# A change to a kernel

A Trainium2 kernel in raw Bass. Each change is traced through the code before it is run; then its result is given, and at the end why.

## The inputs

From the reference program:

~~~python
D_MODEL = 1024
BATCH = 1
SEQ = 1024
DEPTH = 2
CTX_LEN = 256
GRID_W = 64
HEAD_DIM = 64
ROPE_BASE = 10000.0
EPS = 1e-6
NEG_INF = -1e30
ATTN_SCALE = HEAD_DIM ** -0.5
Q_BLOCK = 128
N_EVEN = (DEPTH + 1) // 2
N_ODD = DEPTH // 2
A_HEADS = 8
A_KV_HEADS = 2
A_GROUP = A_HEADS // A_KV_HEADS
WINDOW = 128
A_WIDTH = A_HEADS * HEAD_DIM
B_HEADS = 4
B_VDIM = 2 * HEAD_DIM
B_WIDTH = B_HEADS * B_VDIM
EVEN_SPLITS = (A_WIDTH, A_KV_HEADS * HEAD_DIM, A_KV_HEADS * HEAD_DIM, A_WIDTH,
               B_HEADS * 2 * HEAD_DIM, B_HEADS * 2 * HEAD_DIM, B_WIDTH, B_WIDTH)
EVEN_IN = sum(EVEN_SPLITS)
G_HEADS = 4
G_DK = (D_MODEL // 2) // G_HEADS
G_DV = D_MODEL // G_HEADS
G_RANK = 16
G_TAU = 16.0
G_CHUNK = 64
ODD_SPLITS = (G_HEADS * G_DK, G_HEADS * G_DK, G_HEADS * G_DV, G_HEADS * G_DV, G_RANK, G_RANK)
ODD_IN = sum(ODD_SPLITS)
DEPTH_2 = 1
CHUNK = 64
N_META = 16
POOL_GROUPS = 4
POOL_WINDOWS = (2, 4, 8, 16)
POOL_WIDTH = D_MODEL // 4
CONV_WIDTH = D_MODEL // 4
def setup_inputs(seed=0):
    out = dict(first_inputs(seed))
    for name, value in second_inputs(seed + 1).items():
        if name != "x":
            out[name + "_2"] = value
    return out
def setup_inputs(seed=0):
    import zlib
    import numpy as np
    out = dict(_drawn_inputs(seed))
    spreads = {}
    factors = {'a_q_norm': 8.0,
     'a_k_norm': 8.0,
     'a_sink': 8.0,
     'b_q_norm': 4.919,
     'b_k_norm': 5.105,
     'b_lambda_q1': 44.842,
     'b_lambda_k1': 4.551,
     'b_lambda_q2': 3.817,
     'b_lambda_k2': 2.972,
     'b_subln': 3.238,
     'gla_ba_f': 3.615,
     'gla_ba_b': 3.732,
     'norm1_g_2': 3.06,
     'pool_b_2': 23.271,
     'conv_b_2': 17.583,
     'conv_ln_g_2': 17.068,
     'conv_ln_b_2': 29.606,
     'router_g_b_2': 17.62,
     'router_e_b_2': 41.978,
     'final_g_2': 8.013,
     'norm2_g_2': 6.32}
    for name, (base, spread) in spreads.items():
        noise = np.random.default_rng([zlib.crc32(name.encode()), seed]).standard_normal(out[name].shape)
        drawn = base * np.exp(spread * noise) if base else spread * noise
        out[name] = jnp.asarray(drawn.astype(out[name].dtype))
    for name, factor in factors.items():
        out[name] = (out[name] * factor).astype(out[name].dtype)
    return out
~~~

## The kernel

This version passes the check below. Parts that the changes do not touch are left out, as marked.

~~~python
from contextlib import ExitStack
import itertools
import numpy as np
import concourse.bass as bass
from concourse import mybir
F32 = mybir.dt.float32
F32R = mybir.dt.float32r
BF16 = mybir.dt.bfloat16
ALU = mybir.AluOpType
ACT = mybir.ActivationFunctionType
AX = mybir.AxisListType.X
P = 128
D = 1024
KD = D // P
T = 1024
# ... lines 16 to 27 left out
GC = 64
GH, GDK, GDV = 4, 128, 256
# ... lines 30 to 52 left out
def shape_constants():
# ... lines 54 to 68 left out
    rows, cols = tok // 64, tok % 64
    ang = np.zeros((P, T), np.float32)
    for d in range(P):
        pos = rows if d % HD < 32 else cols
# ... lines 73 to 104 left out
ROUTE_WIDTHS = [("before", P), ("tile_end", 7), ("tile_at", 16), ("spare_off", 16), ("tile_no", 15), ("bound", NTILE + 1), ("column", P),
                ("token_hi", 2 * NTT), ("token_lo", 1), ("order", 4)]
# ... lines 107 to 127 left out
        self.eng, self.sem, self.n = eng, sem, 0
# ... lines 129 to 132 left out
def phase(nc, ctx):
    mine = []
    def sb(name, shape, dt=F32):
        return ctx.enter_context(nc.sbuf_tensor(f"{name}_{nc_tag(nc)}", shape, dt))
    def ps(name, shape, dt=F32):
        return ctx.enter_context(nc.psum_tensor(f"{name}_{nc_tag(nc)}", shape, dt))
    def sem(name):
        if not name.startswith("gp_"):
            mine.append(ctx.enter_context(nc.semaphore(f"{name}_{nc_tag(nc)}")))
            return mine[-1]
        return nc.alloc_semaphore(f"{name}_{nc_tag(nc)}")
# ... lines 144 to 167 left out
def setup_phase(nc, E, dram):
    with ExitStack() as ctx:
        sb, ps, sem = phase(nc, ctx)
# ... lines 171 to 176 left out
        sq = sb("squares", [P, 2, META + NT1])
# ... lines 178 to 186 left out
        def _(eng):
            eng.dma_start(E.par[:], dram["params"]).then_inc(par_in, 16)
            for i in range(0, KD, 2):
                eng.dma_start(tiles[:, i, :], dram["adaln_w0"][i][:, 0:2 * D]).then_inc(w_in[i], 16)
            eng.dma_start(E.con[:], dram["consts"]).then_inc(con_in, 16)
            for i in range(0, KD, 2):
                eng.dma_start(E.X[:, i, X0:X0 + NT1], dram["x0"][:, i, :]).then_inc(x_in[i], 16)
            eng.dma_start(E.mask32[:], dram["masks"]).then_inc(mask_in, 16)
        @block.scalar
        def _(eng):
            for i in range(1, KD, 2):
                eng.dma_start(tiles[:, i, :], dram["adaln_w0"][i][:, 0:2 * D]).then_inc(w_in[i], 16)
            eng.wait_ge(par_in, 16)
            eng.activation(sg[:], col(E.par, PARAM_AT, "cond"), ACT.Exp, scale=-1.0).then_inc(asteps, 1)
            eng.dma_start(E.X[:, :, 0:META], dram["meta"]).then_inc(meta_in, 16)
            for i in range(1, KD, 2):
                eng.dma_start(E.X[:, i, X0:X0 + NT1], dram["x0"][:, i, :]).then_inc(x_in[i], 16)
# ... lines 204 to 273 left out
class Weights:
    def __init__(self, nc, ctx, dram, ring=3, loaded=0):
        tag = nc_tag(nc)
        self.dram, self.ring, self.loaded = dram, ring, loaded
# ... lines 278 to 287 left out
class GlaFront:
    def __init__(self, nc, ctx, E):
        tag = nc_tag(nc)
        def sb(name, shape, dt=F32):
            return ctx.enter_context(nc.sbuf_tensor(f"{name}_{tag}", shape, dt))
        self.rank, self.wa = sb("rank", [RANK_ROWS, NT1], F32R), sb("wa", [RANK_ROWS, GH * GDK], F32R)
# ... lines 294 to 297 left out
        self.M2, self.A2, self.CUM2 = (at(2 * NT1 * i, 2 * NT1).rearrange("p (d n) -> p d n", d=2) for i in range(3))
# ... lines 299 to 301 left out
    def decay_sums(self, eng, g):
        M, CUM = self.M2[:, g % 2, :], self.CUM2[:, g % 2, :]
# ... lines 304 to 309 left out
    def decay_to_end(self, eng, g):
        M, CUM = self.M2[:, g % 2, :], self.CUM2[:, g % 2, :]
# ... lines 312 to 314 left out
    def exps(self, eng, chain, g):
        M, A, CUM = self.M2[:, g % 2, :], self.A2[:, g % 2, :], self.CUM2[:, g % 2, :]
        eng.activation(self.dec[:, g % 4, :], self.bl[:, g % 4, :], ACT.Exp, scale=GLA_SCALE)
        eng.activation(A[:, 0:T], CUM[:, 0:T], ACT.Exp, scale=GLA_SCALE)
        chain(eng.activation(M, M, ACT.Exp, scale=GLA_SCALE))
# ... lines 320 to 324 left out
def gemm_phase(nc, E, wts, jobs, feed, adaln=None, decay_rows=None, spill=None, restore=None, sums=False, branch=None, front=None):
    with ExitStack() as ctx:
        sb, ps, sem = phase(nc, ctx)
# ... lines 328 to 332 left out
        wdram, NSTG, stage, whi, wlo = wts.dram, wts.ring, wts.stage, wts.hi, wts.lo
        NA = 4 if "gate" in kinds else 2
# ... lines 335 to 347 left out
        if feed.norm is not None:
            rstd = feed.norm.sums_of
            ss_done, mean_ready, rstd_ready = sem("square_sums_done"), sem("square_mean_ready"), sem("norm_rstd_ready")
# ... lines 351 to 353 left out
        if sums:
            sq = sb("squares", [P, 3, 512])
# ... lines 356 to 375 left out
        if "rope" in kinds:
# ... lines 377 to 384 left out
            tab_in, xg_ready, aux_done, rope_done, ms_ready, rs_ready = (
# ... lines 386 to 388 left out
        if "gate" in kinds:
# ... lines 390 to 393 left out
            gate_in = [sem(f"gp_gate_loaded{i}") for i in range(4)]
# ... lines 395 to 428 left out
        if front is not None:
# ... lines 430 to 436 left out
            raw = [fr.A2[0:RANK_ROWS, 0, :], fr.CUM2[0:RANK_ROWS, 0, 0:GH * GDK]]
            raw_hi = [fr.A2[0:RANK_ROWS, 1, :], fr.CUM2[0:RANK_ROWS, 1, 0:GH * GDK]]
# ... lines 439 to 447 left out
        for i, j in enumerate(jobs):
            if j.kind == "gate":
# ... lines 450 to 492 left out
        def _(eng):
# ... lines 494 to 513 left out
            if adaln is not None:
# ... lines 515 to 517 left out
                for f in range(4 * KD):
                    if f >= 2:
                        eng.wait_ge(ring_used, 2 * (f - 1))
                    eng.dma_start(ring[:, f % 2, :], adaln["gate"][f] if f < KD else adaln["w"][f - KD]).then_inc(ring_in[f % 2], 16)
            if "gate" in kinds:
                for i, j in enumerate(jobs):
                    if j.kind == "gate":
                        for t, (off, w) in enumerate(j.tiles):
                            if i >= 2:
                                eng.wait_ge(free[(i - 2) % NA], free_before[i - 2] + t + 1)
                            eng.dma_start(gts[i % 2][t], halves(j.a.gates[:, off:off + w])).then_inc(gate_in[2 * (i % 2) + t], 16)
        @block.scalar
        def _(eng):
# ... lines 531 to 549 left out
            def roots(i):
                for t, (off, n) in enumerate(jobs[i].tiles):
# ... lines 552 to 555 left out
                    eng.activation(rs[:, 0:n], aux[0][:, 0:n], ACT.Ln, scale=1.0 / HD, bias=E.eps[:]).then_inc(ms_ready, 1)
                    eng.wait_ge(ms_ready, r + 1)
# ... lines 558 to 565 left out
            def mean_root(t):
                off, n = feed.tiles[t]
                eng.wait_ge(ss_done, t + 1)
# ... lines 569 to 584 left out
            def squares(i):
                for t, (off, n) in enumerate(jobs[i].tiles):
                    x = E.X[:, jobs[i].a.f, X0 + off:X0 + off + n]
                    eng.wait_ge(free[i % NA], free_before[i] + t + 1)
                    if i == 0:
                        eng.activation(E.sums[:, X0 + off:X0 + off + n], x, ACT.Square).then_inc(sq_ready, 1)
                    else:
                        if i >= 2:
                            eng.wait_ge(summed, tiles_before[i - 2] + t + 1)
                        eng.activation(sq[:, t, 0:n], x, ACT.Square).then_inc(sq_ready, 1)
# ... lines 595 to 619 left out
            for i, j in enumerate(jobs):
                if sums and i >= 1:
                    squares(i - 1)
# ... lines 623 to 630 left out
                if j.kind != "gate":
                    next_w(i)
                a = acc[i % NA]
                for t, (off, n) in enumerate(j.tiles):
# ... lines 635 to 666 left out
                    elif j.kind == "gate" and j.a.last:
                        eng.wait_ge(gated, 4 * j.a.f + 2 + t + 1)
                        eng.activation(halves(j.a.hi[:, j.a.f, off:off + n]), merged(t, n), ACT.Copy).then_inc(m_hi, 1)
                if j.kind == "gate":
# ... lines 671 to 698 left out
            if sums:
                squares(NJ - 1)
# ... lines 701 to 707 left out
        def _(eng):
# ... lines 709 to 900 left out
            def log_sigmoid_part(p):
                d, off, n = z_pieces[p]
                eng.wait_ge(ln_done, p + 1)
                eng.scalar_tensor_tensor(fr.M2[:, d, off:off + n], z_part[p % 2][:, 0:n], 0.0, fr.A2[:, d, off:off + n],
# ... lines 905 to 921 left out
            for i, j in enumerate(jobs):
                if last_job[j.w] == i and j.w + 2 < NW and j.kind != "gate":
# ... lines 924 to 929 left out
                for t, (off, n) in enumerate(j.tiles):
# ... lines 931 to 959 left out
                    elif j.kind == "gate":
                        q = order[i, t]
                        eng.wait_ge(mm, done(i, t))
                        eng.wait_ge(gate_in[2 * (i % 2) + t], 16 * (i // 2 + 1))
                        m, gate, x = merged(t, n), gts[i % 2][t], halves(src)
                        if j.a.first:
                            if q >= 6:
                                eng.wait_ge(m_lo, q // 6 * 2 - 2 + t + 1)
                            eng.tensor_tensor(m, x, gate, ALU.mult).then_inc(free[i % NA], 1)
                            eng.wait_ge(free[i % NA], free_before[i] + t + 1)
                        else:
# ... lines 971 to 973 left out
                            eng.tensor_tensor(halves(gtmp[:, 0:n]), x, gate, ALU.mult).then_inc(free[i % NA], 1)
                            eng.wait_ge(free[i % NA], free_before[i] + t + 1)
                            eng.tensor_tensor(m, m, halves(gtmp[:, 0:n]), ALU.add).then_inc(gated, 1)
                if j.kind == "gate" and j.a.last:
# ... lines 978 to 982 left out
                if last_job[j.w] == i and j.w + 2 < NW and j.kind == "gate":
# ... lines 984 to 1009 left out
        def _(eng):
# ... lines 1011 to 1045 left out
            if feed.norm is not None:
                for t, (off, n) in enumerate(feed.tiles):
                    eng.matmul(acc[1][:, t, 0:n], col(E.con, CONST_AT, "ones"), feed.norm.sums_of(off, n),
                               start=True, stop=True).then_inc(ss_done, 1)
# ... lines 1050 to 1113 left out
class Chunk:
    def __init__(self, q, k, v, gate, out, units, sinks=None, frow=None, vcols=None):
        self.q, self.k, self.v, self.gate, self.out, self.units = q, k, v, gate, out, units
        self.sinks, self.frow, self.vcols = sinks, frow, vcols
class ChunkInputs:
    def __init__(self, nc, ctx, NT, NK):
        tag = nc_tag(nc)
        self.qs, self.kh, self.kl = (ctx.enter_context(nc.sbuf_tensor(f"{n}_{tag}", [P, 2, m, NT], F32R))
                                     for n, m in (("q_stack", 2), ("k_hi", NK), ("k_lo", NK)))
        self.vraw = ctx.enter_context(nc.sbuf_tensor(f"v_raw_{tag}", [P, NT], F32))
        self.gate = ctx.enter_context(nc.sbuf_tensor(f"gate_{tag}", [P, 2, NT], F32))
        self.qk_in, self.gate_in = ([nc.alloc_semaphore(f"{n}_loaded{i}_{tag}") for i in range(2)] for n in ("qk", "gate"))
        self.v_in = nc.alloc_semaphore(f"v_loaded_{tag}")
# ... lines 1127 to 1137 left out
    def load_gate(self, ch, c):
        return self.gate[:, c % 2, :], ch.gate, self.gate_in[c % 2]
def attention_phase(nc, E, NT, chunks, mode, inputs, restore=()):
    diff, fox, sink = mode == "diff", mode == "fox", mode == "sink"
    with ExitStack() as ctx:
        sb, ps, sem = phase(nc, ctx)
# ... lines 1144 to 1146 left out
        qs, kh, kl, vraw, gate = inputs.qs, inputs.kh, inputs.kl, inputs.vraw, inputs.gate
        qk_in, v_in, gate_in = inputs.qk_in, inputs.v_in, inputs.gate_in
# ... lines 1149 to 1154 left out
        on = sb("o_n", [P, 4, 2, P])
# ... lines 1156 to 1170 left out
        ss_ready, ms_ready, root_ready = sem("o_square_ready"), sem("o_mean_ready"), sem("o_root_ready")
# ... lines 1172 to 1239 left out
        def _(eng):
            def gated(m):
# ... lines 1242 to 1244 left out
                if m == outs_before[c]:
                    eng.wait_ge(gate_in[c % 2], 16 * (c // 2 + 1))
                n = P * u.rows
                o = oT[:, c % 2, u.q0:u.q0 + n]
                eng.tensor_tensor(o, o, gate[:, c % 2, u.q0:u.q0 + n], ALU.mult).then_inc(out_ready, 1)
# ... lines 1250 to 1290 left out
        def _(eng):
# ... lines 1292 to 1309 left out
            def root(i):
# ... lines 1311 to 1323 left out
                eng.activation(r, r, ACT.Ln, scale=1.0 / P, bias=E.eps[:]).then_inc(ms_ready, 1)
                eng.wait_ge(ms_ready, i + 1)
# ... lines 1326 to 1563 left out
class Wide:
    def __init__(self, chunk, pair, side, qh, ql, blocks, pieces, out, gate=None, frow=None, sinks=None):
        self.chunk, self.pair, self.side, self.qh, self.ql = chunk, pair, side, qh, ql
        self.blocks, self.pieces, self.out, self.gate, self.frow, self.sinks = blocks, pieces, out, gate, frow, sinks
def wide_attention_phase(nc, E, NT, units, keys, values, sink, consts, into=None, ahead=(), early={}):
    with ExitStack() as ctx:
        sb, ps, sem = phase(nc, ctx)
# ... lines 1571 to 1574 left out
        VS, CS, R, QS = min(NV, 2), min(NCK, 3), 4 if sink else 2, 4
# ... lines 1576 to 1587 left out
        if sink:
            gate, sel_raw, sel = sb("gate", [64, 3, 512]), sb("select_raw", [P, P]), sb("select", [P, P], F32R)
            nsc, es = sb("neg_sink_raw", [P, 8]), sb("sink_exp", [P, 2, 4])
        SP = [ps(f"scores{i}", [P, 512]) for i in range(3)]
        ST = [ps(f"scores_t{i}", [P, 512]) for i in range(2)]
# ... lines 1593 to 1601 left out
        gate_in = [sem(f"gate_loaded{i}") for i in range(3)]
# ... lines 1603 to 1648 left out
        def _(eng):
# ... lines 1650 to 1679 left out
            def load_gate(n):
                if n >= 3:
                    eng.wait_ge(out_ready, n - 2)
                for i in range(NP):
                    eng.dma_start(part(gate[:, n % 3, :], i), units[n].gate[i]).then_inc(gate_in[n % 3], 16)
# ... lines 1685 to 1774 left out
        def _(eng):
# ... lines 1776 to 1803 left out
            def output(n):
# ... lines 1805 to 1818 left out
                eng.wait_ge(gate_in[s], 16 * NP * (n // 3 + 1))
                eng.tensor_tensor(o, o, gate[:, s, :], ALU.mult).then_inc(out_ready, 1)
# ... lines 1821 to 1881 left out
        def _(eng):
# ... lines 1883 to 1893 left out
            def pre(n, i):
# ... lines 1895 to 1904 left out
                s, c, cols = SP[p % 3], u.chunk % CS, slice(P * h, P * h + P)
                qx, kx = (qs, kh) if sink else (q2, kl)
                ins = eng.matmul(s[:, 0:k1 - k0], qx[:, n % QS, cols], kx[:, c, k0:k1], start=True, stop=True)
# ... lines 1908 to 1929 left out
                                   start=False, stop=False, skip_group_check=True)
                    else:
                        eng.matmul(s[:, c0:c0 + mw], E.mask[:, 0:P], E.mask[:, m0:m0 + mw], start=False, stop=False,
                                   skip_group_check=True)
                eng.matmul(s[:, c0:512], kl[:, c, tok:tok + P], q2[:, n % QS, c0:512], start=False, stop=True).then_inc(st_done, 1)
            def add_sinks(n):
                if n >= 2:
                    eng.wait_ge(o_read, n - 1)
                eng.matmul(O[n % 2][:], sel[:], q2[:, n % QS, :], start=True, stop=False, skip_group_check=True)
            def pv(n, b):
                u, q = units[n], blocks_before[n] + b
                tok, w, c0, _, _ = u.blocks[b]
                eng.wait_ge(exped, q + 1)
                if fox and b == 0 and n >= 2:
                    eng.wait_ge(o_read, n - 1)
                eng.matmul(O[n % 2][:, c0:512], v1[0:w, u.pair % VS, u.side, tok // P, :], pT[0:w, q % 3, c0:512],
                           start=fox and b == 0, stop=b == len(u.blocks) - 1, skip_group_check=True).then_inc(pv_done, 1)
            for g in range(NG):
                values_t(0, g)
            for i in range(len(units[0].pieces)):
                pre(0, i)
            if NU > 1:
                for i in range(len(units[1].pieces)):
                    pre(1, i)
            rows_t(0)
            if sink:
                eng.wait_ge(sel_ready, 1)
            eng.wait_ge(ones_set, 2)
            for n, u in enumerate(units):
                B = len(u.blocks)
                if n == first_of_pair[u.pair]:
                    eng.wait_ge(t_copied, t_no["v", u.pair, NG - 1] + 1)
                scores_t(n, 0)
                if sink:
                    add_sinks(n)
                for b in range(B):
                    if b + 1 < B:
                        scores_t(n, b + 1)
                    if b == 0:
                        for vg in values_at[n]:
                            values_t(*vg)
                        if n + 1 < NU:
                            rows_t(n + 1)
                    for i in pieces_at(n, b):
                        pre(n + 2, i)
                    pv(n, b)
def gla_phase(nc, E, dram, fr):
    with ExitStack() as ctx:
        sb, ps, sem = phase(nc, ctx)
        NB, NX, NCB, NCH = NT1 // P, T // P, CTX // P, NT1 // GC
        NS = NB - 1
        ST, OX = sb("states", [P, 2, NX, GDV]), sb("o_x", [P, 2, 2, T])
        RUN, k, vraw = fr.run, fr.k, fr.vraw
        q = sb("q", [P, T])
        gate = sb("gate", [P, 2, T])
        v = sb("v", [P, 2, NB, GDV])
        M2, A2, CUM2, dec, dec2 = fr.M2, fr.A2, fr.CUM2, fr.dec, fr.dec2
        QQ, KD = sb("q_decayed", [P, 2, 2, NX, 3, GC]), sb("k_decayed", [P, 2, 2, T])
        KC = sb("k_to_chunk_end", [P, 2, 2, NB, GC])
# ... lines 1989 to 1994 stand in the diff
        AB, OPB = [ps(f"state_att{i}", [P, 512]) for i in range(2)], [ps(f"o_p{i}", [P, 512]) for i in range(2)]
        (qk_in, v_in, z_done, z_read, ln_done, cum_done, e_done, k2_done, kq_done, t_done,
         t_copied, ds_done, state_done, att_done, att_read, att_ready, o_done, o_copied, sq_done, ss_done, ms_ready, rs_done,
         out_done, steps, asteps) = (sem(n) for n in (
             "qk_loaded", "v_loaded", "z_done", "z_read", "ln_done", "cum_done", "exps_done",
# ... lines 2000 to 2005 stand in the diff
        TG = NVG + 2 * NKG
        @block.sync
        def _(eng):
            eng.dma_start(q[:], dram["q"](0)).then_inc(qk_in, 16)
            for h in range(1, GH):
                eng.wait_ge(t_done, TG * (h - 1) + NVG)
                eng.dma_start(vraw[:], dram["v"](h)).then_inc(v_in, 16)
                eng.wait_ge(kq_done, 2 * h)
                eng.dma_start(k[:], dram["k"](h)).then_inc(qk_in, 16)
                eng.dma_start(q[:], dram["q"](h)).then_inc(qk_in, 16)
            eng.wait_ge(qk_in, 32 * GH - 16)
# ... lines 2017 to 2025 stand in the diff
                                  OX[:, h % 2, :, 512 * t:512 * t + 512]).then_inc(stored, 16)
            eng.wait_ge(stored, 32 * GH)
        @block.scalar
        def _(eng):
            chain = Chain(eng, asteps)
            def log1p(g):
                A = A2[:, g % 2, :]
                eng.wait_ge(z_done, g - 1)
                eng.wait_ge(kq_done, g - 1)
                chain(eng.activation(A, Z[:].rearrange("p b n -> p (b n)")[:, 0:NT1], ACT.Abs))
                chain(eng.activation(A, A, ACT.Exp, scale=-1.0))
                eng.activation(A, A, ACT.Ln, bias=1.0).then_inc(ln_done, 1)
            def exps(g):
                eng.wait_ge(cum_done, g - 1)
                fr.exps(eng, chain, g).then_inc(e_done, 1)
            def copy_group(h, i):
                eng.wait_ge(t_done, TG * h + i + 1)
                if i < NVG:
                    if i == 0 and h >= 2:
                        eng.wait_ge(o_done, NX * (h - 1))
                    ins = eng.activation(v[:, h % 2, 2 * i:2 * i + 2, :].rearrange("p b f -> p (b f)"), TR[:], ACT.Copy)
                else:
                    d, j = divmod(i - NVG, NKG)
                    nb = min(4, NB - 4 * j)
                    if i == NVG and h >= 1:
                        eng.wait_ge(state_done, 2 * NS * h)
                    ins = eng.activation(K2T[:, d, 4 * j:4 * j + nb, :].rearrange("p b f -> p (b f)"), TR[:, 0:nb * P], ACT.Copy)
                ins.then_inc(t_copied, 1)
            def out(h, p):
                n = h * NX + p
                eng.wait_ge(o_done, n + 1)
                if p == 0 and h >= 2:
                    eng.wait_ge(stored, 32 * (h - 1))
                eng.activation(OX[:, h % 2, :, p * P:(p + 1) * P],
                               OPB[n % 2][:, 0:256].rearrange("p (e c) -> p e c", e=2), ACT.Copy).then_inc(o_copied, 1)
            def squares(h, t):
# ... lines 2062 to 2069 stand in the diff
                if 2 * h + t:
                    eng.wait_ge(out_done, 2 * h + t)
                eng.activation(rs, Z[:, t, :], ACT.Ln, scale=1.0 / GDV, bias=E.eps[:]).then_inc(ms_ready, 1)
                eng.wait_ge(ms_ready, 2 * h + t + 1)
                eng.activation(rs, rs, ACT.Exp, scale=-0.5).then_inc(rs_done, 1)
            for i in range(TG):
                copy_group(0, i)
            for h in range(GH):
                more = h + 1 < GH
                if more:
                    log1p(2 * h + 2)
                    log1p(2 * h + 3)
                for p in range(NX):
                    if more:
                        copy_group(h + 1, p)
                    out(h, p)
                    if more and p == 1:
                        exps(2 * h + 2)
                    if more and p == 3:
                        exps(2 * h + 3)
                    if h >= 1 and p == 0:
                        squares(h - 1, 0)
# ... lines 2092 to 2104 stand in the diff
            chain = Chain(eng, steps)
            chain(eng.memset(AT[:], 0.0))
            def log_sigmoid(g):
                eng.wait_ge(ln_done, g - 1)
                eng.scalar_tensor_tensor(M2[:, g % 2, :], Z[:].rearrange("p b n -> p (b n)")[:, 0:NT1], 0.0,
                                         A2[:, g % 2, :], ALU.min, ALU.subtract).then_inc(z_read, 1)
                eng.wait_ge(z_read, g - 1)
            def sums(g):
                chain(fr.decay_sums(eng, g))
            def to_end(g):
                chain(fr.chunk_totals(eng, g))
                fr.decay_to_end(eng, g).then_inc(cum_done, 1)
            def halves(x):
                return x.rearrange("p (b j t) -> p b j t", j=2, t=GC)
            def chunk_decay(g, j):
                return dec[:, g % 4, :].rearrange("p (b j) -> p b j", j=2)[:, :, j]
            def keys(g):
                h, d = divmod(g, 2)
                s, near, far = h % 2, 1 - d, d
                if h >= 1:
                    eng.wait_ge(e_done, g - 1)
                if d == 1 and h >= 2:
                    eng.wait_ge(ss_done, 2 * h - 2)
                if d == 0:
                    if h >= 1:
                        eng.wait_ge(qk_in, 32 * h + 16)
                    if h >= 2:
                        eng.wait_ge(o_done, NX * (h - 1))
                if h >= 1:
                    eng.wait_ge(t_done, TG * (h - 1) + NVG + NKG * (d + 1))
                kv, mv = halves(k[:]), halves(M2[:, d, :])
                chain(eng.tensor_tensor(KC[:, s, d, :, :], kv[:, :, far, :], mv[:, :, far, :], ALU.mult))
                eng.tensor_tensor(K2[:, d, :, near, :], kv[:, :, near, :], mv[:, :, near, :], ALU.mult)
                eng.tensor_tensor(K2[:, d, :, far, :], KC[:, s, d, :, :],
                                  chunk_decay(g, near).unsqueeze(2).to_broadcast([P, NB, GC]), ALU.mult).then_inc(k2_done, 1)
            def queries(g):
                h, d = divmod(g, 2)
                s, near, far = h % 2, 1 - d, d
                if g == 0:
                    eng.wait_ge(qk_in, 16)
                eng.tensor_tensor(dec2[:, g % 4, :], chunk_decay(g, 0), chunk_decay(g, 1), ALU.mult)
                for j in (near, far):
                    ins = eng.scalar_tensor_tensor(QQ[:, s, d, :, 2 * j, :], halves(q[:])[:, :, j, :], GDK ** -0.5,
                                                   halves(A2[:, d, 0:T])[:, :, j, :], ALU.mult, ALU.mult)
                    if j == near:
                        chain(ins)
                eng.tensor_tensor(QQ[:, s, d, :, 1, :], QQ[:, s, d, :, 2 - 2 * d, :],
                                  chunk_decay(g, far)[:, 0:NX].unsqueeze(2).to_broadcast([P, NX, GC]), ALU.mult)
                eng.tensor_tensor(KD[:, s, d, :], k[:, 0:T], CUM2[:, d, 0:T], ALU.mult).then_inc(kq_done, 1)
            def states(h):
                eng.wait_ge(kq_done, 2 * h + 2)
                for n in range(NS):
                    for d in range(2):
                        c = chunk_order(d, NX, NCB)[n]
                        i = 2 * (NS * h + n) + d
                        eng.wait_ge(ds_done, i + 1)
                        dsp = AB[i % 2][:, 0:GDV]
                        if n == 0:
                            ins = eng.tensor_copy(RUN[:, d, :], dsp)
                        else:
                            src = RUN[:, d, :] if n < NCB else ST[:, d, n - NCB, :]
                            eng.wait_ge(state_done, i - 1)
                            ins = eng.scalar_tensor_tensor(ST[:, d, n - NCB + 1, :], src, dec2[:, (2 * h + d) % 4, c:c + 1], dsp,
                                                           ALU.mult, ALU.add)
                        ins.then_inc(state_done, 1)
                    if n in (4, 8) and h + 1 < GH:
                        log_sigmoid(2 * h + 1 + n // 4)
            def attend(h, p):
                n = h * NX + p
                eng.wait_ge(att_done, n + 1)
                eng.copy_predicated(AT[:, n % 2, :, :].rearrange("p d c -> p (d c)"),
                                    col(E.con, CONST_AT, "causal", 0, 2 * P).bitcast(mybir.dt.int32),
                                    AB[n % 2][:, 0:2 * P]).then_inc(att_read, 1)
                eng.wait_ge(att_read, n + 1)
                if n >= 2:
                    eng.wait_ge(o_done, n - 1)
# ... lines 2181 to 2193 stand in the diff
            queries(1)
            for h in range(GH):
                more = h + 1 < GH
                f, b = 2 * h + 2, 2 * h + 3
                states(h)
                for p in range(NX):
                    attend(h, p)
                    if more and p == 0:
                        sums(f)
                    if more and p == 1:
                        to_end(f)
                    if more and p == 2:
                        sums(b)
                    if more and p == 3:
                        to_end(b)
                        keys(f)
                    if more and p == 4:
# ... lines 2211 to 2218 stand in the diff
                finish(GH - 1, t)
        @block.tensor
        def _(eng):
            ident = col(E.con, CONST_AT, "ident")
            def group(h, i):
                number = TG * h + i
                if number >= 1:
                    eng.wait_ge(t_copied, number)
                if i < NVG:
                    if i == 0 and h >= 1:
                        eng.wait_ge(v_in, 16 * h)
                    for b in range(2):
                        for e in range(2):
                            ins = eng.transpose(TR[:, (2 * b + e) * P:(2 * b + e + 1) * P],
                                                vraw[:, e, (2 * i + b) * P:(2 * i + b + 1) * P], ident)
                else:
                    d, j = divmod(i - NVG, NKG)
                    eng.wait_ge(k2_done, 2 * h + d + 1)
                    for b in range(4 * j, min(4 * j + 4, NB)):
                        ins = eng.transpose(TR[:, (b - 4 * j) * P:(b - 4 * j + 1) * P],
                                            K2[:, d, b, :, :].rearrange("p j t -> p (j t)"), ident)
                ins.then_inc(t_done, 1)
            def z(g):
                h, d = divmod(g, 2)
                if g >= 3:
                    eng.wait_ge(z_read, g - 2)
                if d == 0 and h >= 3:
                    eng.wait_ge(ms_ready, 2 * h - 4)
                for t, (off, n) in enumerate(TILES1):
                    ins = fr.z(eng, Z[:, t, 0:n], g, off, n)
                ins.then_inc(z_done, 1)
            def state(h, n, d):
                c = chunk_order(d, NX, NCB)[n]
                i = 2 * (NS * h + n) + d
                if i >= 2:
                    eng.wait_ge(state_done, i - 1)
                eng.matmul(AB[i % 2][:, 0:GDV], K2T[:, d, c, :], v[:, h % 2, c, :], start=True, stop=True).then_inc(ds_done, 1)
            def att(h, p):
                n, s = h * NX + p, h % 2
                if p == 0:
                    eng.wait_ge(state_done, 2 * NS * (h + 1))
                    eng.wait_ge(kq_done, 2 * (h + 1))
                elif n >= 2:
                    eng.wait_ge(att_read, n - 1)
                a = AB[n % 2]
                for d in range(2):
                    eng.matmul(a[:, P * d:P * d + P], KD[:, s, d, p * P:(p + 1) * P], QQ[:, s, d, p, 0:3:2, :],
                               start=True, stop=True, skip_group_check=True)
                    rows, cols = slice(GC * d, GC * d + GC), slice(GC + GC * d, GC + GC * d + GC)
                    ins = eng.matmul(a[rows, cols], KC[:, s, d, p, :], QQ[:, s, d, p, 2 - 2 * d, :],
                                     start=True, stop=True, skip_group_check=True)
                ins.then_inc(att_done, 1)
            def o(h, p):
                n, s = h * NX + p, h % 2
                eng.wait_ge(att_ready, n + 1)
                if n >= 2:
                    eng.wait_ge(o_copied, n - 1)
                for e in range(2):
                    acc, es = OPB[n % 2][:, P * e:P * e + P], slice(P * e, P * e + P)
                    eng.matmul(acc, v[:, s, p, es], ATS[:, n % 2, :], start=True, stop=False, skip_group_check=True)
                    for d in range(2):
                        pos = p if d == 0 else NX - 1 - p
                        ins = eng.matmul(acc, ST[:, d, pos, es], QQ[:, s, d, p, d:d + 2, :], start=False, stop=d == 1,
                                         skip_group_check=True)
                ins.then_inc(o_done, 1)
# ... lines 2284 to 2289 stand in the diff
            for i in range(TG):
                group(0, i)
            for h in range(GH):
                more = h + 1 < GH
                eng.wait_ge(t_copied, TG * (h + 1))
                for n in range(NS):
                    if more and n in (0, 5):
                        z(2 * h + 2 + n // 5)
                    for d in range(2):
                        state(h, n, d)
                att(h, 0)
                for p in range(NX):
                    if p + 1 < NX:
                        att(h, p + 1)
                    if more:
                        group(h + 1, p)
# ... lines 2306 to 2316 stand in the diff
    return [nx + c for c in reversed(range(nctx))] + list(reversed(range(nx)))
def moe_phase(nc, E, dram):
    with ExitStack() as ctx:
        sb, ps, sem = phase(nc, ctx)
        NS, R = 5, 8
        flat = E.X[:].rearrange("p k n -> p (k n)")
        NU_ROWS = 3
        rows_of = [sb(f"token_rows{i}", [P, D])[:] for i in range(1)]
        xs = flat[:, 8 * D:10 * D].rearrange("p (t n) -> p t n", n=D)
        yt = flat[:, 0:2 * D].rearrange("p (t n) -> p t n", n=D)
        yg = flat[:, 2 * D:8 * D].rearrange("p (t r n) -> p t r n", r=2, n=D)
        ht = sb("h_tokens", [P, NTT, D])
        fgain = sb("final_rows", [P, D])
        rows_of += [fgain[:]]
        stage = sb("expert_stage", [P, NS, D])
        rows_of += [stage[:, NS - 1, :]]
        whi, wlo = sb("expert_hi", [P, R, D], F32R), sb("expert_lo", [P, R, D], F32R)
        uhi, ulo = sb("slots_hi", [P, 2, D], F32R), sb("slots_lo", [P, 2, D], F32R)
        silu_hid = sb("silu_hidden", [P, 4, EH])
        silu, hid = silu_hid[:, 0:2, :], silu_hid[:, 2:4, :]
        lgt = silu_hid[0:20, :, :].rearrange("p a n -> p (a n)")
        hhi, hlo = sb("hidden_hi", [P, 2, EH], F32R), sb("hidden_lo", [P, 2, EH], F32R)
        wr, rc = sb("router_w", [P, KD, 20]), sb("route_consts", [P, ROUTE_N])
        ss, rstd, fss, frs = (sb(n, [P, NTT]) for n in ("sum_sq", "rstd", "final_sum_sq", "final_rstd"))
        lg = sb("logits", [P, NTT, 20])
        first = sb("first", [P, NTT, 4])
        ge, sel_t, tok_at, col_hot = (
            flat[:, 2 * D + 512 * a:2 * D + 512 * b].rearrange("p (i n) -> p i n", i=2 * NTT) for a, b in ((0, 1), (1, 2), (2, 3), (3, 5)))
        sel_t, tok_at, col_hot = sel_t[:, :, 0:NTILE], tok_at.bitcast(BF16)[:, :, 0:2 * NTILE], col_hot.bitcast(BF16)
        tile_no, column = sb("slot_tile_no", [P, 2 * NTT]), sb("slot_column", [P, 2 * NTT])
        before_b, ones_b, msum_b = sb("before_b", [P, P], BF16), sb("ones_b", [P, P], BF16), sb("mask_b", [P, NTT, NE], BF16)
        inv_f, inv = sb("slot_token_f", [P, NTILE]), sb("slot_token", [P, NTILE], mybir.dt.uint32)
        s1, s2, t4, ex, gs = (sb(n, [P, NTT, 4]) for n in ("sel1", "sel2", "tmp4", "ex", "gsel"))
        m, rem, sm, gw, v1, v2 = (sb(n, [P, NTT]) for n in ("m", "rem", "sm", "gw", "v1", "v2"))
        m1, m2, slot, tmp = (sb(n, [P, NTT, NE]) for n in ("mask1", "mask2", "slot", "slot_tmp"))
        cw = sb("comb_w", [P, 2, NTT])
        cnt, over, incl, adj = (sb(n, [P, NE]) for n in ("count", "spare", "spare_sum", "spare_at"))
        cmp = sb("count_over", [P, NE, 7])
        sl = sb("slot_of", [P, 2, NTT])
        second_f, place = sb("second_choice", [P, NTILE]), sb("slot_place", [P, NTILE], mybir.dt.uint32)
        tcmp = flat[0:1, 2 * D + 2560:2 * D + 2560 + NSPARE * NE].rearrange("p (s e) -> p s e", e=NE)
        tsum, texp = sb("spare_count", [1, NSPARE]), sb("spare_expert", [1, NSPARE], mybir.dt.int32)
        TX, YP = ps("slots_t", [P, D]), ps("expert_out", [P, D])
        UP, HT = [ps(f"expert_up{i}", [P, 512]) for i in range(2)], ps("hidden_t", [P, 512])
        LG, LGT, POS, INV, CNT = HT[:, 0:NTT * 20], UP, UP[1], UP[0], HT[:, 256:256 + NE]
        TF = [TX, YP]
        wr_in, small_in, wr_ready, t_done, copied, squared, ms_ready, rs_ready, half_done, half_copied, logits_done = (
            sem(n) for n in ("router_loaded", "small_loaded", "router_ready", "transposed", "copied", "squared",
                             "mean_square_ready", "rstd_ready", "logits_t_done", "logits_t_copied", "logits_done"))
        x_in, x_out, masks_ready, pos_done, places_ready, inverse_done, inverse_ready, experts_ready, u_ready = (
            sem(n) for n in ("exp_in", "exp_out", "masks_ready", "positions_done", "places_ready", "inverse_done",
                             "inverse_ready", "experts_ready", "u_ready"))
        u_stored = [sem(f"token_rows_stored{i}") for i in range(NU_ROWS)]
        w_in = [sem(f"expert_loaded{i}") for i in range(NS)]
        w_hi, w_lo, used = sem("expert_hi_ready"), sem("expert_lo_ready"), sem("expert_used")
        u_hi, u_lo, h_t, silu_done, h_ready, h_hi, h_lo, y_ready = (sem(n) for n in (
            "slots_hi_ready", "slots_lo_ready", "hidden_t_done", "silu_done", "hidden_ready", "hidden_hi_ready",
            "hidden_lo_ready", "expert_out_ready"))
        slots_cleared, fgain_in = sem("slots_cleared"), sem("final_gain_loaded")
        xs_in, y_out = [sem(f"gp_slots_loaded{i}") for i in range(2)], [sem(f"gp_expert_stored{i}") for i in range(2)]
# ... lines 2377 to 2398 left out
        def _(eng):
            eng.dma_start(wr[:], dram["router_w"]).then_inc(wr_in, 16)
            eng.dma_start(rc[:], dram["route"]).then_inc(small_in, 16)
            expert = {}
            for n, (j, i) in enumerate(units):
                if n == NS - 1:
                    for t in range(NTT):
                        eng.wait_ge(u_ready, t + 1)
                        eng.dma_start(dram["normed"][P * t:P * t + P, :], rows_of[t % NU_ROWS]).then_inc(u_stored[t % NU_ROWS], 16)
                    for s in range(NU_ROWS):
                        eng.wait_ge(u_stored[s], 16 * ((NTT - s + NU_ROWS - 1) // NU_ROWS))
                    eng.dma_start(fgain[:], dram["final_row"].to_broadcast([P, D])).then_inc(fgain_in, 16)
                if n >= NS:
                    eng.wait_ge(w_lo, n - NS + 1)
                if j < NE:
                    src = dram["exp_w"][j][:, D * i:D * i + D]
                else:
# ... lines 2416 to 2419 left out
                    src = dram["exp_w"][bass.ds(expert[j], 1)].rearrange("e p n -> p (e n)")[:, D * i:D * i + D]
                eng.dma_start(stage[:, n % NS, :], src).then_inc(w_in[n % NS], 16)
            def expert_rows(t):
                rows = dram["expert_out"][:, :].rearrange("(r t p) n -> t p r n", r=2, p=P)
# ... lines 2424 to 2429 left out
            for t in range(NTT):
# ... lines 2431 to 2434 left out
                eng.dma_start(dram["y"][P * t:P * t + P, :], ht[:, t, :]).then_inc(E.y_stored, 16)
            eng.wait_ge(E.y_stored, 16 * NTT)
        @block.gpsimd
        def _(eng):
            def slots_in(j):
                if j >= 2:
                    eng.wait_ge(t_done, NTT + j - 1)
                eng.indirect_dma_start(
                    out=xs[:, j % 2, :], out_offset=None, in_=dram["normed"][:, :],
                    in_offset=bass.IndirectOffsetOnAxis(ap=inv[:, j:j + 1], axis=0),
                    bounds_check=T - 1, oob_is_err=False).then_inc(xs_in[j % 2], 16)
            def expert_out(j):
                eng.wait_ge(y_ready, j + 1)
                eng.indirect_dma_start(
                    out=dram["expert_out"][:, :], out_offset=bass.IndirectOffsetOnAxis(ap=place[:, j:j + 1], axis=0),
# ... lines 2450 to 2467 left out
        def _(eng):
# ... lines 2469 to 2489 left out
            eng.activation(rstd[:], ss[:], ACT.Ln, scale=1.0 / D, bias=E.eps[:]).then_inc(ms_ready, 1)
            eng.wait_ge(ms_ready, 1)
# ... lines 2492 to 2581 left out
            chain(eng.tensor_copy(before_b[:], col(rc, ROUTE_AT, "before")))
# ... lines 2583 to 2785 left out
def build(nc, d):
    TAGS.update(n=0, used=[])
    with ExitStack() as ctx:
        def sb(name, shape, dt=F32):
            return ctx.enter_context(nc.sbuf_tensor(name, shape, dt))
# ... lines 2791 to 2798 left out
        def split_tiles(c, width):
            return [c.enter_context(nc.sbuf_tensor(f"act_{n}_{nc_tag(nc)}", [P, KD, width], F32R)) for n in ("hi", "lo")]
# ... lines 2801 to 2832 left out
        with ExitStack() as c:
# ... lines 2834 to 2844 left out
            gemm_phase(nc, E, wts,
                       [Job(n, 0, KD, (hi, lo, 0), TILES1, kind[f][0], out=R1[f] if kind[f][0] == "rope" else P1[f], **kind[f][1])
                        for n, f in enumerate(order)], modulated(0, hi, lo), adaln=dict(w=d["adaln_w1"], gate=d["adaln_g0"], cond=d["cond"]))
# ... lines 2848 to 2860 left out
        for g in range(2):
            for i in range(10):
# ... lines 2863 to 2873 left out
                units.append(Wide(g, 0, g, four(R1[2 * g:2 * g + 2, 0]), four(R1[2 * g:2 * g + 2, 1]), wide, pieces,
                                  four(O1[2 * g:2 * g + 2]), gate=four(P1[6 + 2 * g:8 + 2 * g]), sinks=4 * g))
# ... lines 2876 to 2900 left out
        gla_phase(nc, E, dict(
            q=lambda h: P2[h][:, 0:T], k=lambda h: P2[4 + h],
            v=lambda h: P2[8 + 2 * h:10 + 2 * h].rearrange("e p n -> p e n"),
            gate=lambda h: P2[16 + 2 * h:18 + 2 * h, :, 0:T].rearrange("e p n -> p e n"),
# ... lines 2905 to 2956 left out
        with ExitStack() as c:
# ... lines 2958 to 2966 left out
            for f in range(KD):
                for b, (k0, k1) in enumerate(((0, 2), (2, 4), (4, 8))):
                    jobs.append(Job(f, k0, k1, (hi, lo, k0), XT, "gate", f=f, first=b == 0, last=b == 2,
# ... lines 2970 to 3053 left out
~~~

## The check

Each version is built for the chip and then run in the instruction-level simulator with its race detector on. The run must end, and the outputs must be finite and agree with the reference within bounds. A version can fail by a data race, a semaphore race, a deadlock, NaN or inf, wrong values, a read of memory that it has not written, or a refusal by the build. The simulator fills memory that was never written with NaN and refuses most reads of bytes that still belong to an earlier tile. The race detector takes semaphore waits and drains, with what follows from them, as order. Queue order serves between TensorE's matmuls and transposes, except in the row-tile case below; on another engine it does not order a compute instruction's write after an earlier compute instruction's read, whatever the distance. It also counts as data races, when nothing orders them, two engines on one PSUM bank and 32-partition quadrant, reads included; two matmuls from different row tiles of one tiling mode into one bank and quadrant; and two Pool instructions in which different Q7 cores both read or both write the same 16 partitions, the cores being counted from each operand's start partition. A wait on an engine's compute instruction covers its earlier compute instructions. Most reads of SBUF or PSUM bytes last written under another tensor's name are refused, padding included.

## Change 1, to the kernel above

~~~diff
--- before.py
+++ after.py
@@ -1989,6 +1989,7 @@
         K2, K2T = sb("k_to_end", [P, 2, NB, 2, GC]), sb("k_to_end_t", [P, 2, NB, GDK])
         AT, ATS = sb("att", [P, 2, 2, P]), sb("att_sum", [P, 2, P])
         rs = fr.root
+        last_gate = M2.rearrange("p d n -> p (d n)")[:, 0:2 * T].rearrange("p (e n) -> p e n", e=2)
         sq = K2[:, 1].rearrange("p b j t -> p (b j t)")[:, 0:1024].rearrange("p (e n) -> p e n", e=2)
         Z = ps("z", [P, 3, 512])
         TR = ps("tr", [P, 512])
@@ -2000,6 +2001,7 @@
              "k_to_end_ready", "kq_done", "t_done", "t_copied", "ds_done", "state_done", "att_done", "att_read", "att_ready",
              "o_done", "o_copied", "sq_done", "ss_done", "mean_square_ready", "rs_done", "out_done", "dve_steps", "act_steps"))
         gate_in, stored = sem("gp_gate_loaded"), sem("gp_stored")
+        last_gate_in = sem("gp_last_gate_loaded")
         load_exp_ln(nc)
         block = ctx.enter_context(nc.Block())
         NVG, NKG = 5, 3
@@ -2017,9 +2019,13 @@
         @block.gpsimd
         def _(eng):
             for h in range(GH):
-                if h >= 1:
-                    eng.wait_ge(out_done, 2 * h)
-                eng.dma_start(gate[:], dram["gate"](h)).then_inc(gate_in, 16)
+                if h < GH - 1:
+                    if h >= 1:
+                        eng.wait_ge(out_done, 2 * h)
+                    eng.dma_start(gate[:], dram["gate"](h)).then_inc(gate_in, 16)
+                if h == GH - 2:
+                    eng.wait_ge(kq_done, 2 * GH)
+                    eng.dma_start(last_gate, dram["gate"](GH - 1)).then_inc(last_gate_in, 16)
                 for t in range(2):
                     eng.wait_ge(out_done, 2 * h + t + 1)
                     eng.dma_start(dram["out"](h)[:, :, 512 * t:512 * t + 512],
@@ -2062,8 +2068,8 @@
                 eng.wait_ge(o_copied, NX * h + 4 * t + 4)
                 if t == 0:
                     eng.wait_ge(t_done, TG * min(h + 2, GH))
-                if t == 1:
-                    eng.wait_ge(ss_done, 2 * h + 1)
+                if 2 * h + t:
+                    eng.wait_ge(ss_done, 2 * h + t)
                 eng.activation(sq[:], OX[:, h % 2, :, 512 * t:512 * t + 512], ACT.Square).then_inc(sq_done, 1)
             def root(h, t):
                 eng.wait_ge(ss_done, 2 * h + t + 1)
@@ -2092,13 +2098,15 @@
                     if h >= 1 and p == 2:
                         squares(h - 1, 1)
                         root(h - 1, 0)
-                    if h >= 1 and p == 7:
+                    if h >= 1 and p == (7 if more else 4):
                         root(h - 1, 1)
+                    if not more and p == 5:
+                        squares(h, 0)
                 if more:
                     for i in range(NX, TG):
                         copy_group(h + 1, i)
+            squares(GH - 1, 1)
             for t in range(2):
-                squares(GH - 1, t)
                 root(GH - 1, t)
         @block.vector
         def _(eng):
@@ -2181,13 +2189,17 @@
                 eng.tensor_tensor(ATS[:, n % 2, :], AT[:, n % 2, 0, :], AT[:, n % 2, 1, :], ALU.add).then_inc(att_ready, 1)
             def finish(h, t):
                 eng.wait_ge(rs_done, 2 * h + t + 1)
-                eng.wait_ge(gate_in, 16 * (h + 1))
+                if h < GH - 1:
+                    eng.wait_ge(gate_in, 16 * (h + 1))
+                else:
+                    eng.wait_ge(last_gate_in, 16)
                 cols = slice(512 * t, 512 * t + 512)
                 for e in range(2):
                     o = OX[:, h % 2, e, cols]
                     ins = eng.scalar_tensor_tensor(o, o, col(E.par, PARAM_AT, "out_norm", e), rs, ALU.mult, ALU.mult)
                 chain(ins)
-                eng.tensor_tensor(OX[:, h % 2, :, cols], OX[:, h % 2, :, cols], gate[:, :, cols], ALU.mult).then_inc(out_done, 1)
+                g = gate if h < GH - 1 else last_gate
+                eng.tensor_tensor(OX[:, h % 2, :, cols], OX[:, h % 2, :, cols], g[:, :, cols], ALU.mult).then_inc(out_done, 1)
             keys(0)
             keys(1)
             queries(0)
@@ -2211,8 +2223,10 @@
                         queries(f)
                     if more and p == 5:
                         keys(b)
-                    if h >= 1 and p in (6, 7):
+                    if h >= 1 and more and p in (6, 7):
                         finish(h - 1, p - 6)
+                    if not more and p in (4, 6):
+                        finish(h - 1, (p - 4) // 2)
                 if more:
                     queries(b)
             for t in range(2):
@@ -2284,6 +2298,8 @@
             def sum_squares(h, t):
                 eng.wait_ge(sq_done, 2 * h + t + 1)
                 eng.wait_ge(z_read, min(2 * h + 6, 2 * GH) - 2)
+                if h == GH - 1:
+                    eng.wait_ge(ms_ready, 2 * h + t - 1)
                 for e in range(2):
                     ins = eng.matmul(Z[:, t, :], col(E.con, CONST_AT, "ones"), sq[:, e, :], start=e == 0, stop=e == 1)
                 ins.then_inc(ss_done, 1)
@@ -2306,11 +2322,12 @@
                     o(h, p)
                     if h >= 1 and p in (1, 3):
                         sum_squares(h - 1, p // 2)
+                    if not more and p == 6:
+                        sum_squares(h, 0)
                 if more:
                     for i in range(NX, TG):
                         group(h + 1, i)
-            for t in range(2):
-                sum_squares(GH - 1, t)
+            sum_squares(GH - 1, 1)
 def chunk_order(d, nx, nctx):
     if d == 0:
         return [nx + c for c in range(nctx)] + list(range(nx))
~~~

### Trace

1. The diff in order.
- New view `last_gate`: the first 2·T = 2048 floats of `M2`, as [P, 2, 1024].
- New semaphore `last_gate_in`, raised by one DMA.
- gpsimd: heads 0 to 2 load `gate`. At h = 2 there is also a wait on `kq_done` for 8, then a DMA into `last_gate`.
- `squares`: the `ss_done` wait becomes 2h+t, for both halves (`sq`, a view of `K2[:, 1]`).
- Scalar loop: in head 3, `root(2, 1)` moves to p = 4 and `squares(3, 0)` to p = 5. `squares(3, 1)` stands alone after the loop.
- `finish`: head 3 waits on `last_gate_in` and multiplies by `last_gate`.
- Vector loop: in head 3, the finishes of head 2 move to p = 4 and 6.
- `sum_squares`: head 3 also waits on `ms_ready` (banks `Z[:, 0]`, `Z[:, 1]`). `sum_squares(3, 0)` moves to p = 6 and `sum_squares(3, 1)` follows the loop.

2. Constants: GH = 4, NX = 8, T = 1024, NT1 = 1280, NB = 10, NS = 9, TG = 11. `last_gate` covers `M2[:, 0, 0:1280]` and `M2[:, 1, 0:768]`. `M2` is a [P, 2, NT1] rearrangement of 2·NT1 contiguous columns, so merging and resplitting is regular. Each half is a run of 1024, the shape of `gate(3)`. Later steps stay inside one partition row. No SBUF is added.

3. Does the DMA overwrite live `M2` data? The last reader is `keys(7)` at h = 2, p = 5, with `mv = halves(M2[:, d, :])`. `queries(7)` follows it on the vector queue and raises `kq_done`. Each `queries` raises it once, for g = 0 to 7, so 8 means `queries(7)` has completed, and that wait covers the earlier vector instructions, the KC and K2 products of `keys(7)` included. The scalar writer is `exps(7)`, the sixth `e_done`. `keys(7)` waits `e_done` ≥ 6, so it is ordered too. `log_sigmoid(7)`, the sums and `to_end(7)` are earlier vector work. In head 3 `more` is false, so none of these runs again. TensorE's transposes read `K2`, not `M2`. The line `eng.wait_ge(kq_done, 2 * GH)` closes this.

4. Could `rs = fr.root` lie inside `M2`? Its definition is left out. The earlier schedule bears on it: in head h, `root(h-1, 0)` writes `rs` at p = 2, and `finish(h-1, 0)` reads it at p = 6. Meanwhile `M2[:, 0]` holds what `keys(f)` needs at p = 3, and `M2[:, 1]` is live until p = 5. An overlap would already destroy one of them. `dec2` and `ST` are likewise live beside `M2` in heads 0 to 2, so head 3's reads of them are not hit.

5. Does the gpsimd queue block on `kq_done` while something before `queries(7)` needs it? At h = 2 it has stored heads 0 and 1 (`stored` = 64), passed `out_done` ≥ 4 and issued `gate(2)`. Before `queries(7)`, the scalar `out(2, 0)` needs `stored` ≥ 32, already present. `finish(1, 1)` at h = 2, p = 7 gives `out_done` = 4 and needs `gate_in` 32, issued earlier. Nothing before `queries(7)` needs a store of head 2. The later `out(3, 0)` needs 64, issued before this wait. No cycle here.

6. Gate counts. `gate_in` reaches 48, and `finish(2, t)` waits for 48. `gate(2)` is issued after `out_done` ≥ 4, hence after gate 1 was used, so DMA completions do not mix. `last_gate_in` has a single DMA and is compared with 16, the full count. With "gp_" in its name it comes from `alloc_semaphore`. The total of semaphores cannot be formed from the printed lines. One `gla_phase` call is printed.

7. `sq` reuse. Number the halves m = 2h+t. `squares` m now waits `ss_done` ≥ m, which is `sum_squares` m-1, the last reader of `sq`. For m = 0 no earlier reader exists. `squares(3, 0)` at p = 5 waits `o_copied` ≥ 28, raised by `out(3, 3)`, and reads columns 0 to 511, written by `out(3, 0)` to `out(3, 3)`. It also waits `t_done` ≥ 44, so no transpose still reads `K2`. `squares(3, 1)` waits `o_copied` ≥ 32 and `ss_done` ≥ 7. `keys(b)` writes of `K2[:, 1]` stop at head 2 and keep their `ss_done` ≥ 2h-2 wait.

8. `Z` banks. `sum_squares(3, 0)` writes the bank that `root(2, 0)` reads. That read is the fifth `ms_ready`, and the wait is 2·3+0-1 = 5. `sum_squares(3, 1)` waits for 6, the read by `root(2, 1)`. While `root(3, 0)` reads bank 0, `sum_squares(3, 1)` writes bank 1, which is a separate bank; the Trainium skill's PSUM page makes a collision a matter of one bank and quadrant. For `sum_squares(2, 0)` against `root(1, 0)`: its `sq_done` ≥ 5 comes from a scalar instruction after `root(1, 1)` at h = 2, p = 7. `z_read` ≥ 6 covers the z data of group 7.

9. Head 3 waits across three engines.
- Scalar p = 0: `squares(2, 0)` gives `sq_done` 5. TensorE p = 1: `sum_squares(2, 0)` gives `ss_done` 5. Scalar p = 2: `squares(2, 1)`, then `root(2, 0)`, which needs `out_done` 4, present.
- TensorE p = 3: `o(3, 3)` needs `o_copied` 26 from `out(3, 1)`; then `sum_squares(2, 1)` gives `ss_done` 6.
- Vector p = 4: `attend(3, 4)` needs `att_done` 29, issued by TensorE at p = 3, and `o_done` 27. Then `finish(2, 0)` needs `rs_done` 5 and gives `out_done` 5.
- Scalar p = 4: `out(3, 4)` needs `o_done` 29. TensorE's `o(3, 4)` needs `att_ready` 29, raised before `finish(2, 0)`. `root(2, 1)` then needs `ss_done` 6 and `out_done` 5.
- Vector p = 5: `attend(3, 5)`. TensorE p = 5: `o(3, 5)` needs `o_copied` 28. Scalar p = 5: `out(3, 5)`, then `squares(3, 0)` gives `sq_done` 7.
- TensorE p = 6: `o(3, 6)` needs `att_ready` 31, raised by `attend(3, 6)` before `finish(2, 1)`. `sum_squares(3, 0)` needs `sq_done` 7, reachable since scalar p = 5 needs `o_done` 30, and the earlier `o_copied` 28, `t_done` 44 and `ss_done` 6.
- TensorE p = 7: `o(3, 7)` needs `att_ready` 32, after `finish(2, 1)`, which needs `rs_done` 6 from scalar p = 4.
Every wait points backwards.

10. The tail. Scalar: `squares(3, 1)`, `root(3, 0)` (needs `ss_done` 7, `out_done` 6), `root(3, 1)` (needs `ss_done` 8, `out_done` 7). TensorE issues `sum_squares(3, 1)` after `o(3, 7)` and waits `sq_done` 8, which comes before the roots. Vector: `finish(3, 0)` needs `rs_done` 7 and gives 7; `finish(3, 1)` needs 8. `rs` has one buffer, and each root waits for the previous `out_done`, so it is not overwritten early. gpsimd then stores, reaching `stored` = 128 = 32·GH.

11. `OX` hazards. Moved `finish(2, t)` rewrites slot 0 while `out(3, p)` writes slot 1, so they are disjoint. Squares of the same half precede its root in scalar order, and `rs_done` carries that. `out(3, 0)` waits `stored` ≥ 64 before touching slot 1, and store 5 cannot be issued sooner, because `finish(2, 0)` depends on a root after `out(3, 0)`.

12. Operands. `g[:, :, cols]` is [P, 2, 512] for both choices, in SBUF, elementwise on the vector engine. The reads of `last_gate` come after `last_gate_in`, under `M2`'s own tensor name, so the bytes are written and owned.

13. Weighing: no fault was found. The riskiest access is the DMA into `M2`, and `eng.wait_ge(kq_done, 2 * GH)` closes it. The remaining doubt lies in the unprinted allocation of `fr` and the semaphore total. The forecast is that the check passes.

Verdict before the run: it passes the check (chance of passing: 93 in 100).

### Result

The version passed the check. It also gave the right result on a Trainium2 chip.

## Why change 1 passed

A near version failed with a semaphore race:

~~~text
SemaphoreRace: DVE (I-14015) waits for semaphore $146 gp_gate_loaded_299 >= 48, which can be met by Pool (I-13165) (incremented it to 48) and also by Pool (I-13167) (incremented it to 64): on hardware the wait may pass after either.
~~~

From that version to this one:

~~~diff
--- before.py
+++ after.py
@@ -2002,4 +2002,5 @@
              "o_done", "o_copied", "sq_done", "ss_done", "mean_square_ready", "rs_done", "out_done", "dve_steps", "act_steps"))
         gate_in, stored = sem("gp_gate_loaded"), sem("gp_stored")
+        last_gate_in = sem("gp_last_gate_loaded")
         load_exp_ln(nc)
         block = ctx.enter_context(nc.Block())
@@ -2025,5 +2026,5 @@
                 if h == GH - 2:
                     eng.wait_ge(kq_done, 2 * GH)
-                    eng.dma_start(last_gate, dram["gate"](GH - 1)).then_inc(gate_in, 16)
+                    eng.dma_start(last_gate, dram["gate"](GH - 1)).then_inc(last_gate_in, 16)
                 for t in range(2):
                     eng.wait_ge(out_done, 2 * h + t + 1)
@@ -2189,5 +2190,8 @@
             def finish(h, t):
                 eng.wait_ge(rs_done, 2 * h + t + 1)
-                eng.wait_ge(gate_in, 16 * (h + 1))
+                if h < GH - 1:
+                    eng.wait_ge(gate_in, 16 * (h + 1))
+                else:
+                    eng.wait_ge(last_gate_in, 16)
                 cols = slice(512 * t, 512 * t + 512)
                 for e in range(2):
~~~

Each count now names one load. In the near version gpsimd issued `gate(2)` and then, after `eng.wait_ge(kq_done, 2 * GH)`, the load into `last_gate`, both on `gate_in`. `kq_done` reaches 8 at `queries(7)`, at the end of head 2, while `finish(2, 0)` comes only at p = 4 of head 3, so no wait on the first load separates the two. The message shows it: the vector wait for 48 can be met by I-13165, which raises the count to 48, and by I-13167, which raises it to 64.

The message gives that rule. The DMA page gives the hardware reason: several engines post increments independently, so with two DMAs in flight on one semaphore the later one's early increments can stand in for the earlier one's missing ones. `finish(2, t)` could then likely multiply by gate bytes that had not landed. The near version was not run on a chip.

Here `gate_in` ends at 48, with each earlier load consumed before the next is issued (`eng.wait_ge(out_done, 2 * h)`), and `last_gate_in` has one increment of 16.

The other exposed point is the overwrite of `M2`. `eng.wait_ge(kq_done, 2 * GH)` holds it back until `queries(7)`, hence also the vector reads of `keys(7)`, have finished. No run shown removes that wait.

The trace in hindsight. The forecast was right. Steps 3 and 6 decided it: `kq_done` 8 covers the last readers of `M2`, and `gate_in` stops at 48 while `last_gate_in` is one DMA against 16. The recount agrees: `t_done` 44, `ms_ready` 5 and 6, `stored` 128, and the backward waits of step 9. Step 6 found the counts clean but did not say what a shared semaphore would have done, which is the near version's fault. Step 4 rested on the left-out definition of `fr.root`, and step 6 left the semaphore total open. The build and the simulator settle the total and find no conflict over `rs`; the chip run gave the right result.

To carry over. When a change prefetches a second DMA before the first one's count is consumed, check whether both raise one semaphore. If they do, and the second DMA is not ordered after the first one's increments either, a wait for the first count does not prove that the first buffer has landed.
